# A change to a kernel

A Trainium2 kernel in raw Bass. Each change is traced through the code before it is run; then its result is given, and at the end why.

## The inputs

From the reference program:

~~~python
D_MODEL = 1024
BATCH = 1
SEQ = 1024
DEPTH = 1
HEAD_DIM = 64
N_DIFF_HEADS = 4
DIFF_V_DIM = 2 * HEAD_DIM
N_SB_HEADS = 8
DIFF_QK_WIDTH = N_DIFF_HEADS * 2 * HEAD_DIM
DIFF_V_WIDTH = N_DIFF_HEADS * DIFF_V_DIM
SB_WIDTH = N_SB_HEADS * HEAD_DIM
MIX_WIDTH = DIFF_V_WIDTH + SB_WIDTH
QKV_WIDTH = 2 * DIFF_QK_WIDTH + DIFF_V_WIDTH + 3 * SB_WIDTH
QKV_SPLITS = (DIFF_QK_WIDTH, 2 * DIFF_QK_WIDTH, 2 * DIFF_QK_WIDTH + DIFF_V_WIDTH,
              2 * DIFF_QK_WIDTH + DIFF_V_WIDTH + SB_WIDTH,
              2 * DIFF_QK_WIDTH + DIFF_V_WIDTH + 2 * SB_WIDTH)
D_FF = 2816
CONV_WIDTH = 3
N_BUCKETS = 32
MAX_DISTANCE = 128
Q_BLOCK = 128
RMS_EPS = 1e-6
N_Q_HEADS = 8
N_KV_HEADS = 2
WINDOW = 128
ATTN_BLOCK = WINDOW
ROPE_THETA = 10000.0
MLSTM_HEADS = 4
MLSTM_HEAD_DIM = 128
MLSTM_CHUNK = 64
CONV_WIDTH_2 = 4
D_FF_2 = -(-8 * D_MODEL // (3 * 256)) * 256
NORM_EPS = 1e-6
ATTN_Q_WIDTH = N_Q_HEADS * HEAD_DIM
ATTN_KV_WIDTH = N_KV_HEADS * HEAD_DIM
def setup_inputs(seed=0):
    out = dict(first_inputs(seed))
    for name, value in second_inputs(seed + 1).items():
        if name != "x":
            out[name + "_2"] = value
    return out
def setup_inputs(seed=0):
    import zlib
    import numpy as np
    out = dict(_drawn_inputs(seed))
    spreads = {}
    factors = {'lambda_q1': 3.807,
     'lambda_k1': 2.765,
     'lambda_q2': 36.486,
     'conv_b': 6.666,
     'b_ada_2': 2.702,
     'g_pre_mix_2': 3.89,
     'g_post_mix_2': 4.034,
     'conv_b_2': 64.0,
     'attn_sinks_2': 60.403,
     'mlstm_norm_w_2': 5.517,
     'g_pre_ffn_2': 3.221,
     'g_post_ffn_2': 4.134}
    for name, (base, spread) in spreads.items():
        noise = np.random.default_rng([zlib.crc32(name.encode()), seed]).standard_normal(out[name].shape)
        drawn = base * np.exp(spread * noise) if base else spread * noise
        out[name] = __import__('jax').numpy.asarray(drawn.astype(out[name].dtype))
    for name, factor in factors.items():
        out[name] = (out[name] * factor).astype(out[name].dtype)
    return out
~~~

## The kernel

This version passes the check below. Parts that the changes do not touch are left out, as marked.

~~~python
import math
from contextlib import ExitStack
from collections import namedtuple
import numpy as np
import concourse.bass as bass
from concourse import mybir
F32 = mybir.dt.float32
F32R = mybir.dt.float32r
I32 = mybir.dt.int32
ALU = mybir.AluOpType
ACT = mybir.ActivationFunctionType
AX = mybir.AxisListType.X
P = 128
S = 1024
D = 1024
HALF = 512
KT = D // P
NB = S // P
DFF = 2816
NJ = DFF // P
# ... lines 21 to 31 left out
NL, ND = NJ - 2, NJ - 3
N_QKV, N_WO, N_FFN, N_PROJ, N_GATE, N_EARLY, N_BR, N_OUT = 24, 15, 3 * NJ + 11, 23, 16, 8, 8, 16
C_QKV = 0
C_WO = C_QKV + N_QKV
C_FFN1 = C_WO + N_WO
# ... lines 37 to 41 left out
C_OUT = C_BR + N_BR
C_FFN2 = C_OUT + N_OUT
N_CHUNKS = C_FFN2 + N_FFN
RAW = 2
SL = 3
# ... lines 47 to 85 left out
def build(nc, A):
    ctx = ExitStack()
    with ctx:
        at = [-(-nc.sbuf_base // 32) * 32]
        def place(name, shape, dt=F32, offset=None):
            if offset is None:
                offset = at[0]
                at[0] += -(-4 * int(np.prod(shape[1:])) // 32) * 32
            return nc.alloc_sbuf_tensor_at(name, shape, dt, offset=offset, align_bytes=32)
        raw = place("raw", [P, RAW, 1024])
        wh = place("wh", [P, SL, 1024], F32R)
        wl = place("wl", [P, SL, 1024], F32R)
        HH_AT = at[0]
        hh = place("hh", [P, KT, S], F32R)
        hl = place("hl", [P, KT, S], F32R)
        hhf = place("hhf", [P, KT, S], F32, HH_AT)
        hlf = place("hlf", [P, KT, S], F32, HH_AT + 4 * KT * S)
        hh_read = hh[:].bitcast(F32)
        ARENA = 26 * S + 64
        ARENA_AT = at[0]
        arena = place("arena", [P, ARENA])
        ah = place("ah", [P, KT, S], F32R, ARENA_AT)
# ... lines 108 to 114 stand in the diff
        modc = place("modc", [P, 48])
        foldc = place("foldc", [P, 32])
        small = place("small", [P, P])
        dsm = place("dsm", [P, 64])
        ps = ctx.enter_context(nc.psum_tensor("ps", [P, 8 * HALF], F32))
        def T(n, k=1):
            return arena[:, n * S:(n + k) * S]
# ... lines 122 to 127 left out
        def bank(b, n=1):
            return ps[:, b * HALF:(b + n) * HALF]
# ... lines 130 to 145 left out
        gate0 gate1 b_sg b_a b_m b_s b_hi b_lo x2_in out_d
        """.split()
        Z = namedtuple("Semaphores", names)(*[ctx.enter_context(nc.semaphore(n)) for n in names])
        e_dram = nc.dram_tensor("e_scratch", (HD_DIFF, P, ONEHOT_W), F32, kind="Internal").ap()
# ... lines 150 to 155 stand in the diff
        strips = lambda t: [t[:, i * HALF:(i + 1) * HALF] for i in range(t.shape[1] // HALF)]
        NRM1 = NormBuffers(sq=strips(T(16, 2)) + strips(T(21, 2)), rstd=[bank(6), bank(7)], tmp=[[bank(4), bank(5)], strips(T(19, 2))], total=strips(T(23)))
        flat = lambda t: t.rearrange("p f t -> p (f t)")
        SPLIT_H = ([hh[:, f] for f in range(KT)], [hl[:, f] for f in range(KT)])
        SPLIT_A = ([ah[:, f] for f in range(KT)], [al[:, f] for f in range(KT)])
        JOBS, SB_JOBS = 8, 4
        Q_T, K_T = [T(0), T(2)], [T(1), T(3)]
        HV = [T(4 + r).rearrange("p (b n) -> p b n", b=NB) for r in range(2)]
        HVT = T(6)
        O1 = [T(7 + i) for i in range(JOBS)]
        S_U = [T(15), T(16), T(11)]
        S_B = [[T(17), T(18)], [T(19), T(20)]]
        S_AT = [[T(21), T(22)], [T(23), T(24)]]
# ... lines 169 to 222 left out
        def last_turn(s):
            side, lo, hi = turned(s)[-1]
# ... lines 225 to 244 left out
        GATED = [(gated[:, b, 0], gated[:, b, 1]) for b in range(2)]
        CG, CV = [T(20), T(21)], [T(22), T(23)]
# ... lines 247 to 272 left out
        def unit(group, u):
# ... lines 274 to 278 left out
        def unit_chunk(group, u, p):
            i, half = T_UNITS[u]
            c0 = (C_FFN1, C_FFN2)[group // 2]
            return (tail_at(c0) + 7 * half if group % 2 else c0 + 4 * half) + 2 * i + p
# ... lines 283 to 291 left out
        ML_SUBS = [(2 * h + c, h, c, k, max(0, (k - 4 * c) * P)) for h in range(HD_ML) for c in range(2)
# ... lines 293 to 338 left out
        B_G = [[arena[:, R4 + (2 * r + i) * S:R4 + (2 * r + i + 1) * S] for i in range(2)] for r in range(2)]
        B_T = [[arena[:, UNITS_AT + (2 * r + i) * S:UNITS_AT + (2 * r + i + 1) * S] for i in range(2)] for r in range(2)]
        def ffn_gate(c0, j):
            return c0 + 3 * j + 3
        def tail_at(c0):
# ... lines 344 to 349 stand in the diff
            def x_part(first, end, half, sem):
                sp.dma_start(X1.rearrange("p (f t) -> p f t", f=KT)[:, first:end, half_of(half)],
                             A.x.rearrange("f p t -> p f t")[:, first:end, half_of(half)]).then_inc(sem, 16)
            x_part(0, 4, 0, Z.x_in0)
            x_part(4, KT, 0, Z.x_in1)
            for c in range(RAW):
                sp.dma_start(raw[:, c], A.w[c]).then_inc((Z.raw0, Z.raw1)[c], 16)
            x_part(0, KT, 1, Z.x_in2)
            def load(c, s, n):
                sp.wait_ge(Z.split_done, n)
                sp.dma_start(raw[:, s], A.w[bass.ds(c, 1)].rearrange("a p n -> p (a n)")).then_inc(
                    (Z.raw0, Z.raw1)[s], 16)
            def weights(c):
                sp.wait_ge(Z.split_done, c - RAW + 1)
                sp.dma_start(raw[:, c % RAW], A.w[c]).then_inc((Z.raw0, Z.raw1)[c % RAW], 16)
            for c in range(RAW, 6 + RAW):
                weights(c)
            for s in range(FILL_STEPS):
                if s < 48:
                    if s == 0:
                        sp.wait_ge(Z.n_lo, 16)
                    else:
                        sp.wait_ge(Z.mod_acc, s)
                    sp.dma_start(MOD_IN, A.w_ada[s % 8, :, (s // 8) * 1024:(s // 8 + 1) * 1024]).then_inc(Z.mod_in, 16)
                for n in range(6, C_WO + SL):
                    if split_step(n) == s:
                        weights(n + RAW)
            first = C_WO + SL + RAW
            loops = (N_CHUNKS - first) // RAW
# ... lines 379 to 386 stand in the diff
                pool.wait_ge((Z.raw0, Z.raw1)[r], loaded)
                pool.sem_inc(Z.pace, 1)
                pool.tensor_copy(wh[:, s], raw[:, r]).then_inc(Z.wt_hi, 1)
                pool.wait_ge(Z.wt_hi, n + 1)
                pool.tensor_tensor(wl[:, s], raw[:, r], wh[:, s].bitcast(F32), ALU.subtract).then_inc(Z.split_done, 1)
            for c in range(6):
                if c >= SL:
                    pool.wait_ge(Z.chunk_done, c - SL + 1)
                split(c % RAW, c % SL, 16 * (c // RAW + 1), c)
            def split_chunks(first, end):
                with pool.Fori(0, (end - first) // (RAW * SL)) as i:
                    for u in range(RAW * SL):
                        c = first + u
                        pool.wait_ge(Z.chunk_done, i * (RAW * SL) + (c - SL + 1))
                        split(c % RAW, c % SL, i * (16 * SL) + 16 * (c // RAW + 1), i * (RAW * SL) + c)
                for c in range(end - (end - first) % (RAW * SL), end):
                    pool.wait_ge(Z.chunk_done, c - SL + 1)
                    split(c % RAW, c % SL, 16 * (c // RAW + 1), c)
# ... lines 405 to 410 left out
            def o_split(i):
                pool.wait_ge(Z.o_norm, 2 * i + 2)
                pool.wait_ge(Z.d_w, A_N - NB - SB_N + i)
                pool.tensor_copy(hh[:, i], O1[i]).then_inc(Z.o_hi, 1)
                pool.wait_ge(Z.o_hi, i + 1)
                pool.tensor_tensor(hl[:, i], O1[i], hh_read[:, i], ALU.subtract).then_inc(Z.o_lo, 1)
            for s in range(FILL_STEPS):
# ... lines 418 to 420 left out
                for n in range(6, C_WO + SL):
                    if split_step(n) == s:
                        pool.wait_ge(Z.chunk_done, n - SL + 1)
                        split(n % RAW, n % SL, 16 * (n // RAW + 1), n)
# ... lines 425 to 431 stand in the diff
                    t = hhf[:, f, quarter(q)]
                    pool.tensor_tensor(t, Q_TMP[q][f // 2], t, ALU.add).then_inc(Z.q_px, 1)
        @block.tensor
        def _(pe):
            def product(out, slot, k, xh, xl, start, stop):
                w = slice(k * P, (k + 1) * P)
                pe.matmul(out, wh[:, slot, w], xh, start=start, stop=False)
                pe.matmul(out, wh[:, slot, w], xl, start=False, stop=False)
                return pe.matmul(out, wl[:, slot, w], xh, start=False, stop=stop)
# ... lines 441 to 491 left out
            def a_scores(s):
# ... lines 493 to 510 left out
                if i < SB_JOBS:
                    for side in range(2):
                        pe.matmul(bank(2 * side, 2)[:, w - P:w], masks[:, 0], masks[:, 1], start=False, stop=True,
                                  skip_group_check=True).then_inc(Z.z_full, 1)
            def a_turn(s, side, lo, hi):
                n = T_AT["a", s, side, lo]
                if job(s) < SB_JOBS:
                    pe.wait_ge(Z.s_a, 2 * s + side + 1)
                    src = S_B[side][s % 2]
                else:
                    pe.wait_ge(Z.d_w, s - SB_N + 1)
                    src = D_P0[s % 3]
# ... lines 523 to 567 left out
            for s in range(A_END):
# ... lines 569 to 579 left out
                for n, turn in enumerate(turning[1:]):
                    count = min(left, -(-left // (len(turning) - n)))
# ... lines 582 to 643 left out
            def last_quarters(c, gate_read, value_read):
                def down(q, f, i):
                    m = KT * q + f
                    if i == 0:
                        if m < 2:
                            pe.wait_ge(Z.t_y, 16 + T_BANK[0].index(Q_BANK[m]) + 1)
                        elif m < 4:
# ... lines 651 to 659 stand in the diff
                    last = product(bank(Q_BANK[m])[:, 0:QUARTER], (c + i) % SL, f, xh[:, quarter(q)], xl[:, quarter(q)], i == 0, i == 2)
                    if i == 2:
                        last.then_inc(Z.t_dn, 1)
                for i in range(3):
                    for f in range(4):
                        down(0, f, i)
# ... lines 666 to 677 left out
            def ffn(c0, use, x, act):
                fb = NL * use
                gate_free = (Z.g_cv, 2) if use == 0 else (Z.g_lin, 1)
                val_free = (Z.v_cv, 2) if use == 0 else (Z.f_prod, 1)
                gate_base, val_base = (0, 0) if use == 0 else (fb, fb)
                def up(j, c):
                    pe.wait_ge(Z.split_done, c + 1)
                    pe.wait_ge(gate_free[0], j * gate_free[1] + gate_base)
                    tile(slot_of[0], 0, x)
                    pe.wait_ge(Z.split_done, c + 2)
                    pe.wait_ge(val_free[0], j * val_free[1] + val_base)
                    tile(slot_of[1], 2, x)
                def down(j, b, c, slot):
                    pe.wait_ge(Z.split_done, c + 1)
                    pe.wait_ge(Z.a_lo, j + (fb + 1))
                    for o in range(16):
                        f, half = o % KT, o // KT
                        pe.wait_ge(Z.dn_free, j * 16 + (16 * ND * use + o + 1))
# ... lines 696 to 705 stand in the diff
                            pe.wait_ge(Z.n_lo, ready + k + 1)
                        last = product(bank(b), c % SL, k, x[0][k][:, half_of(half)], x[1][k][:, half_of(half)], k == 0, k == KT - 1)
# ... lines 708 to 730 left out
                pe.wait_ge(Z.split_done, c0 + 9)
                pe.wait_ge(Z.h_lo, 4 * head + 3)
                for o in range(16):
# ... lines 734 to 736 left out
                    elif o == 2:
                        gate_read(head, 2)
                    elif o == 3:
                        value_read(head, 2)
                    pe.wait_ge(Z.dn_free, 16 * ND * use + o + 1)
                    last = product(bank(4 + o % 4), (c0 + 8) % SL, f, act[0][0][:, t], act[0][1][:, t], True, True)
# ... lines 743 to 759 stand in the diff
                    for f in features:
                        if i == 0:
                            half_free(half, f)
                        last = product(bank(T_BANK[half][f]), c % SL, f, xh[:, half_of(half)], xl[:, half_of(half)], i == 0, i == 2)
# ... lines 764 to 767 left out
                def half_free(half, f):
                    b = T_BANK[half][f]
                    if half == 0 and f < 4:
                        pe.wait_ge(Z.dn_free, 16 * ND * (use + 1) + f + 1)
                    elif half == 0:
                        (gate_read, value_read)[b // 2](tail, b % 2)
                    elif f < 2:
# ... lines 775 to 777 left out
                    elif f < 4:
                        (gate_read, value_read)[f - 2](tail, 3)
                    elif f == 4:
# ... lines 781 to 789 stand in the diff
                low, high = range(4), range(4, KT)
                half_down(0, 0, range(KT))
                half_down(1, 0, low)
                half_down(2, 0, low)
# ... lines 794 to 799 stand in the diff
                gate_read(tail, 2)
                half_tile(tail, 3, 0)
# ... lines 802 to 883 left out
            def m_scores(s):
                w, h, c, k, lo = ML_SUBS[s]
# ... lines 886 to 925 left out
            def w_turn(n, g, jp):
# ... lines 927 to 934 left out
                blocks = range(4 * jp, 4 * jp + 4) if n else range(1, 8, 2)
# ... lines 936 to 970 left out
            for s in range(W_STEPS):
# ... lines 972 to 993 left out
                for i, turn in enumerate(turning[1:]):
                    count = -(-left // (len(turning) - i))
# ... lines 996 to 1021 left out
        def _(act):
# ... lines 1023 to 1092 left out
            def projected(use, y, x, split, shift, first_units):
# ... lines 1094 to 1163 left out
            def fill_out(n):
                i, kind, half = 1 + n // 6, n // 2 % 3, n % 2
                dst = (Q_T[i % 2], K_T[i % 2], HVT)[kind]
# ... lines 1167 to 1180 left out
            def turn_out(s, side, lo, hi):
                act.wait_ge(Z.t_full, T_AT["a", s, side, lo] + 1)
                dst = S_AT[side][s % 2] if job(s) < SB_JOBS else D_WT[s % 2]
# ... lines 1184 to 1189 left out
            def d_exp(s, m):
# ... lines 1191 to 1193 left out
                dst, i = D_P1[s % 2] if m else D_P0[s % 3], 2 * (s % 2) + m
# ... lines 1195 to 1277 left out
            def pace(sem, value):
                act.wait_ge(sem, value)
                act.sem_inc(Z.pace, 1)
# ... lines 1281 to 1497 left out
            def m_weights(steps):
                for s in steps:
                    w, h, c, k, lo = ML_SUBS[s]
# ... lines 1501 to 1610 left out
            def gates_load(f):
                if f >= 2:
                    act.wait_ge(Z.b_m, f - 1)
                act.dma_start(B_G[f % 2][0], sg_dram[4 + f]).then_inc((Z.gate0, Z.gate1)[f % 2], 16)
                act.dma_start(B_G[f % 2][1], sg_dram[12 + f]).then_inc((Z.gate0, Z.gate1)[f % 2], 16)
# ... lines 1616 to 1619 left out
            for f in range(KT):
                act.wait_ge((Z.gate0, Z.gate1)[f % 2], 32 * (f // 2 + 1))
                for i in range(2):
                    act.activation(B_G[f % 2][i], B_G[f % 2][i], ACT.Sigmoid).then_inc(Z.b_sg, 1)
                act.wait_ge(Z.b_s, f + 1)
                act.activation(SPLIT_A[0][f], B_T[f % 2][0], ACT.Copy).then_inc(Z.b_hi, 1)
                if f + 2 < KT:
                    gates_load(f + 2)
            act.preload_act_table_set("natural_log_exp_and_others")
# ... lines 1629 to 1656 stand in the diff
                              hhf[:, first:end, half_of(half)]).then_inc(Z.out_d, 16)
            YF2 = [hlf[:, f] for f in range(KT)]
# ... lines 1659 to 1693 left out
        def _(dve):
# ... lines 1695 to 1707 left out
                def add(f, half):
                    n, total = (KT - 1) * half + f, nrm.rstd[half]
                    dve.wait_ge(Z.n_sq, KT * half + f + 1)
                    if f > 1:
                        dve.wait_ge(Z.n_sum, n - 1)
                    dve.tensor_tensor(nrm.total[half] if f == KT - 1 else total, total, nrm.sq[f], ALU.add).then_inc(Z.n_sum, 1)
# ... lines 1714 to 1726 left out
                            add(f, 1)
            def tail_sum(use, y, half, f):
# ... lines 1729 to 1735 stand in the diff
                dve.wait_ge(Z.r_sq, KT * r + f + 1)
                if f > 1:
# ... lines 1738 to 1740 left out
            def post(use, y, x, gain, r, half, first=0, end=KT):
                t = half_of(half)
                def add(f):
                    dve.wait_ge(Z.f_y, 16 * use + KT * half + f + 1)
                    dve.tensor_tensor(x[f][:, t], post_tmp(use, f), x[f][:, t], ALU.add).then_inc(Z.f_x, 1)
# ... lines 1746 to 1748 left out
                if first == 0 and half and use < 3:
                    dve.wait_ge(Z.n_lo, 16 * (use + 1) + KT)
# ... lines 1751 to 1779 left out
            def unit_low(group, u):
                i, half, t, _, _ = unit(group, u)
                hi, lo = unit_gated(group, u)
                dve.wait_ge(Z.h_hi, 4 * group + u + 1)
                dve.tensor_tensor(lo[:, t], CV[i][:, t], hi[:, t].bitcast(F32), ALU.subtract).then_inc(Z.h_lo, 1)
            def projected(use, y, f_gain, x, n_gain, split, shift):
                r = 4 * use
                for half in range(2):
                    for f in range(1, KT):
                        running_add(r + 2 * half, half, f)
                    for f in range(KT):
                        post(use, y, x, f_gain, r + 2 * half, half, f, f + 1)
                        if f >= 2:
                            running_add(r + 2 * half + 1, half, f - 1)
                    running_add(r + 2 * half + 1, half, KT - 1)
                    norm(use + 1, x, n_gain, r + 2 * half + 1, split, shift, half)
# ... lines 1796 to 1916 left out
            def down_sums(y, j, use, c):
                dve.wait_ge(Z.dn_free, j * 16 + (16 * ND * use + 4))
                for o in range(16):
                    f, half = o % KT, o // KT
                    if o < 15:
                        dve.wait_ge(Z.dn_done, j * 15 + (15 * ND * use + o + 1))
                    else:
                        dve.wait_ge(Z.chunk_done, c + 1)
                    t = y[f][:, half * HALF:(half + 1) * HALF]
                    dve.tensor_tensor(t, bank(4 + o % 4), t, ALU.add).then_inc(Z.dn_free, 1)
# ... lines 1927 to 1935 left out
            def unit_taps(group, u, p):
# ... lines 1937 to 1939 left out
                src = bank(banks[p])
# ... lines 1941 to 2074 left out
            for n in range(N_PROJ):
# ... lines 2076 to 2109 left out
                if 14 <= n < 19:
                    i = n - 14
                    dst = T(i)
# ... lines 2113 to 2120 left out
            def m_diag(s):
                w, h, c, k, lo = ML_SUBS[s]
# ... lines 2123 to 2227 left out
            for f in range(KT):
# ... lines 2229 to 2235 left out
                dve.wait_ge(Z.b_a, f + 1)
                dve.wait_ge(Z.b_m, f + 1)
                dve.tensor_tensor(t, t, u, ALU.add).then_inc(Z.b_s, 1)
                dve.wait_ge(Z.b_hi, f + 1)
                dve.tensor_tensor(SPLIT_A[1][f], t, SPLIT_A[0][f].bitcast(F32), ALU.subtract).then_inc(Z.b_lo, 1)
            Y2t, X2t = [T(16 + f) for f in range(KT)], [hhf[:, f] for f in range(KT)]
            YF2 = [hlf[:, f] for f in range(KT)]
            dve.wait_ge(Z.x2_in, 16)
            projected(2, Y2t, lambda f: foldc[:, 16 + f:17 + f], X2t, lambda f: foldc[:, 24 + f:25 + f], SPLIT_A, 24)
            def ffn2_step(j, b, c, sums):
                sums()
                dve.wait_ge(Z.g_lin, j + (NL + 1))
                dve.wait_ge(Z.chunk_done, c + 2)
                dve.tensor_tensor(CV[b], bank(2, 2), CG[b], ALU.mult).then_inc(Z.f_prod, 1)
                dve.wait_ge(Z.a_hi, j + (NL + 1))
                dve.tensor_tensor(GATED[b][1], CV[b], GATED[b][0].bitcast(F32), ALU.subtract).then_inc(Z.a_lo, 1)
# ... lines 2252 to 2258 stand in the diff
                unit_low(2, u)
            product2(2, 3)
            down_first(YF2, 1, C_FFN2 + 8, 0, 4)
            unit_low(2, 3)
            dve.wait_ge(Z.h_lo, 12)
# ... lines 2264 to 2273 stand in the diff
                product2(3, u)
                unit_low(3, u)
            dve.wait_ge(Z.dn_free, 4 + 32 * ND)
            for f in range(KT):
                tail_sum(1, YF2, 0, f)
# ... lines 2279 to 2284 stand in the diff
            unit_low(3, 2)
            tail2_post(0, 6, KT)
# ... lines 2287 to 2305 left out
            def quarter_residual(q, f):
                dve.wait_ge(Z.f_y, Q_Y3 + KT * q + f + 1)
                t = X2t[f][:, quarter(q)]
# ... lines 2309 to 2311 left out
                if f >= 2:
                    quarter_add(f - 1)
# ... lines 2314 to 2319 stand in the diff
                    quarter_residual(0, f - 1)
                if f + 2 < KT:
# ... lines 2322 to 2339 left out
def kernel(**a):
# ... lines 2341 to 2345 left out
    part = lambda w, i: w[:, i * P:(i + 1) * P]
    qkv = chunks(np.concatenate([part(w, i) for three in ((sq, sk, sv), (dq, dk, dv)) for i in range(4) for w in three], axis=1), N_QKV)
    w_o = chunks(np.concatenate([a["w_o"][0][512:], a["w_o"][0][:512]], axis=0), KT)
    up = chunks(a["w_up"][0], 2 * NJ)
# ... lines 2350 to 2402 left out
~~~

## The check

Each version is built for the chip and then run in the instruction-level simulator with its race detector on. The run must end, and the outputs must be finite and agree with the reference within bounds. A version can fail by a data race, a semaphore race, a deadlock, NaN or inf, wrong values, a read of memory that it has not written, or a refusal by the build. The simulator fills memory that was never written with NaN and refuses most reads of bytes that still belong to an earlier tile.

## Change 1, to the kernel above

~~~diff
--- before.py
+++ after.py
@@ -108,7 +108,9 @@
         al = place("al", [P, KT, S], F32R, ARENA_AT + 4 * KT * S)
         gated = place("gated", [P, 2, 2, S], F32R, ARENA_AT + 4 * 16 * S)
         gated2 = place("gated2", [P, 2, S], F32R, ARENA_AT + 4 * 24 * S)
+        MASKS_AT = at[0]
         masks = place("masks", [P, 4, P], F32R)
+        weight_sum = place("weight_sum", [P, HALF], F32, MASKS_AT)
         cols = place("cols", [P, N_COLS])
         mats = place("mats", [P, N_KEPT])
         wsm = place("wsm", [P, 80])
@@ -150,6 +152,9 @@
         x2_dram = nc.dram_tensor("x2_scratch", (P, KT * S), F32, kind="Internal").ap()
         m_dram = nc.dram_tensor("m_scratch", (HD_ML, S), F32, kind="Internal").ap()
         sg_dram = nc.dram_tensor("gate_scratch", (20, P, S), F32, kind="Internal").ap()
+        Reused = namedtuple("Reused", "x_sum x_hi x_lo copied c_sum x2_out0 x2_out1 a21_out a21_in x2_in0 x2_in1")
+        R = Reused(x_sum=Z.b_a, x_hi=Z.b_hi, x_lo=Z.b_lo, copied=Z.b_sg, c_sum=Z.b_s, x2_out0=Z.x_in0, x2_out1=Z.x_in1,
+                   a21_out=Z.x_in2, a21_in=Z.mask_in, x2_in0=Z.x2_in, x2_in1=Z.tab)
         block = ctx.enter_context(nc.Block())
         X1 = T(8, 8)
         Y1 = T(0, 8)
@@ -344,6 +349,34 @@
             return c0 + 3 * NL + 3
         def half_of(half):
             return slice(half * HALF, (half + 1) * HALF)
+        ST_FIRST = 4
+        ST_N = NL - ST_FIRST
+        ST_UNITS, ST_BLOCKS = 9, 7
+        C_ST = ffn_gate(C_FFN2, ST_FIRST)
+        ST_DONE = NL + ST_FIRST
+        ST_LAST = ST_DONE + 2 * ST_N
+        def counted(c):
+            return c + (ST_UNITS - 3) * ST_N if c >= tail_at(C_FFN2) else c
+        def st_unit(n, i):
+            return n * ST_UNITS + (C_ST + i + 1)
+        def st_slot(n, i):
+            h = (2 * (C_ST % SL) + ST_UNITS * n + i) % (2 * SL)
+            return h // 2, h % 2
+        LO, HI = slice(0, HALF), slice(HALF, S)
+        S_F32 = [[hhf[:, i, LO] for i in range(4)], [hhf[:, i, HI] for i in range(4)],
+                 [hhf[:, 4 + i, LO] for i in range(4)], [hhf[:, 4 + i, HI] for i in range(4)]]
+        S_LOW = [[hh[:, i, LO] for i in range(4)], [hh[:, i, HI] for i in range(4)],
+                 [hh[:, 4 + i, LO] for i in range(4)], [hh[:, 4 + i, HI] for i in range(4)]]
+        S_HIGH = [[al[:, i, HI] for i in range(4)], [ah[:, i, HI] for i in range(4)],
+                  [gated2[:, i // 2, half_of(i % 2)] for i in range(4)], [gated[:, 0, i // 2, half_of(i % 2)] for i in range(4)]]
+        S_AT_HI = {2: 0, 1: 1, 0: 2, 3: 3}
+        A_BLOCK = {(r, q): [(ah[:, 4 * q + i, half_of(r)], al[:, 4 * q + i, half_of(r)]) for i in range(4)]
+                   for r, q in ((0, 0), (0, 1), (1, 0), (1, 1))}
+        S_BLOCK = [[(S_HIGH[m][i], S_LOW[m][i]) for i in range(4)] for m in range(4)]
+        ST_GATE, ST_SUM, ST_SUM7, ST_COPY = T(20), T(22)[:, LO], T(22)[:, HI], T(23)[:, LO]
+        A21_DRAM = [sg_dram[0:4, :, half_of(i)].rearrange("f p t -> p f t") for i in range(2)]
+        A21 = [T(8 * i, 4).rearrange("p (f t) -> p f t", f=4)[:, :, HI] for i in range(2)]
+        x2_half = lambda half: (x2_dram.rearrange("p (f t) -> p f t", f=KT)[:, :, half_of(half)], hhf[:, :, half_of(half)])
         BY_HALF = [(f, half) for half in range(2) for f in range(KT)]
         @block.sync
         def _(sp):
@@ -379,8 +412,33 @@
             with sp.Fori(0, loops) as i:
                 for s in range(RAW):
                     load(i * RAW + (first + s), (first + s) % RAW, i * RAW + (first + s - 1))
-            for c in range(first + loops * RAW, N_CHUNKS):
+            for c in range(first + loops * RAW, C_ST + 2):
                 weights(c)
+            sp.wait_ge(Z.split_done, st_unit(0, 5))
+            sp.dma_start(raw[:, C_ST % RAW], A.w[C_ST + 2]).then_inc((Z.raw0, Z.raw1)[C_ST % RAW], 16)
+            def st_load(n, u):
+                c, r = n * 3 + C_ST, (C_ST + 3 * u) % RAW
+                load(c, r, n * ST_UNITS + (st_unit(0, 6) - ST_UNITS))
+                load(c + 1, 1 - r, n * ST_UNITS + (st_unit(0, 8) - ST_UNITS))
+                load(c + 2, r, n * ST_UNITS + st_unit(0, 5))
+            with sp.Fori(0, (ST_N - 2) // 2) as i:
+                for u in range(2):
+                    st_load(i * 2 + (1 + u), 1 + u)
+            last = ST_N - 1
+            for c in range(3 * last, 3 * last + 3):
+                sp.wait_ge(Z.split_done, (st_unit(last - 1, 6), st_unit(last - 1, 8), st_unit(last, 5))[c - 3 * last])
+                sp.dma_start(raw[:, (C_ST + c) % RAW], A.w[C_ST + c]).then_inc((Z.raw0, Z.raw1)[(C_ST + c) % RAW], 16)
+            for c in range(tail_at(C_FFN2), N_CHUNKS):
+                n = c - tail_at(C_FFN2)
+                sp.wait_ge(Z.split_done, (st_unit(last, 6), st_unit(last, 8))[n] if n < RAW else counted(c) - RAW + 1)
+                sp.dma_start(raw[:, c % RAW], A.w[c]).then_inc((Z.raw0, Z.raw1)[c % RAW], 16)
+                if n == 0:
+                    sp.wait_ge(Z.chunk_done, st_unit(last, 6))
+                    for i in range(2):
+                        sp.dma_start(A21[i], A21_DRAM[i]).then_inc(R.a21_in, 16)
+                elif n in (2, 3):
+                    dram, x2 = x2_half(n - 2)
+                    sp.dma_start(x2, dram).then_inc((R.x2_in0, R.x2_in1)[n - 2], 16)
         @block.gpsimd
         def _(pool):
             def split(r, s, loaded, n):
@@ -425,7 +483,101 @@
             pool.wait_ge(Z.chunk_done, N_QKV)
             for i in range(JOBS - 1):
                 o_split(i)
-            split_chunks(C_WO + SL, N_CHUNKS)
+            def split_chunk(c):
+                pool.wait_ge(Z.chunk_done, counted(c) - SL + 1)
+                split(c % RAW, c % SL, 16 * (c // RAW + 1), c)
+            def x_sums(phase):
+                for i in range(4):
+                    n = 4 * phase + i
+                    (s1, s2, s3, s4), strip = [t[i] for t in S_F32], S_F32
+                    a = [[(t[i][0].bitcast(F32), t[i][1].bitcast(F32)) for t in (A_BLOCK[r, 0], A_BLOCK[r, 1])] for r in range(2)]
+                    dst, p, q, op = ((s1, *a[1][1], ALU.add), (s3, *a[1][0], ALU.add), (s1, s1, s3, ALU.add), (s2, *a[0][0], ALU.add),
+                                     (s3, s2, s3, ALU.subtract), (s2, s1, s2, ALU.subtract), (s4, *a[0][1], ALU.add),
+                                     (s4, s4, s2, ALU.subtract))[phase]
+                    if n == 0:
+                        pool.wait_ge(Z.n_lo, 64)
+                        pool.wait_ge(R.x2_out0, 32)
+                    if phase == 3 and i == 0:
+                        pool.wait_ge(R.x2_out1, 32)
+                    if phase in (2, 4, 5, 7):
+                        pool.wait_ge(R.x_sum, KT + n - 3)
+                    pool.tensor_tensor(dst, p, q, op).then_inc(R.x_sum, 1)
+            def x_low(m):
+                for i in range(4):
+                    n = KT + 4 * S_AT_HI[m] + i
+                    pool.wait_ge(R.x_hi, n + 1)
+                    pool.tensor_tensor(S_LOW[m][i], S_F32[m][i], S_HIGH[m][i].bitcast(F32), ALU.subtract).then_inc(R.x_lo, 1)
+            split_chunks(C_WO + SL, C_FFN2 + 10)
+            for c, phases in ((10, (0, 1, 2)), (11, (3, 4)), (12, ()), (13, (5, 6)), (14, (7,))):
+                for phase in phases:
+                    x_sums(phase)
+                split_chunk(C_FFN2 + c)
+            x_low(2)
+            def st_split(n, u, between=None):
+                g, v = (C_ST + 3 * u) % RAW, (C_ST + 3 * u + 1) % RAW
+                loads = lambda k: n * 3 + (C_ST + k)
+                raws = (Z.raw0, Z.raw1)
+                b11, b21, b12, b22 = raw[:, g, LO], raw[:, g, HI], raw[:, v, LO], raw[:, v, HI]
+                ops, units = n * 13 + C_ST, n * ST_UNITS + C_ST
+                def part(i, src, hi_count, first_use=None):
+                    slot, at_half = st_slot(u, i)
+                    w = slice(at_half * HALF, (at_half + 1) * HALF)
+                    if isinstance(n, int) and n == 0 and i < 6:
+                        pool.wait_ge(Z.chunk_done, C_ST - 2 + i // 2)
+                    else:
+                        pool.wait_ge(Z.chunk_done, units + (i - 5))
+                    pool.sem_inc(Z.pace, 1)
+                    pool.tensor_copy(wh[:, slot, w], src).then_inc(Z.wt_hi, 1)
+                    pool.wait_ge(Z.wt_hi, ops + hi_count)
+                    pool.tensor_tensor(wl[:, slot, w], src, wh[:, slot, w].bitcast(F32), ALU.subtract).then_inc(Z.split_done, 1)
+                def weight_add(dst, p, q, splits, count):
+                    pool.wait_ge(Z.split_done, units + splits)
+                    pool.wait_ge(Z.wt_hi, ops + count)
+                    pool.tensor_tensor(dst, p, q, ALU.subtract).then_inc(Z.wt_hi, 1)
+                def arrived(k):
+                    r, c = (C_ST + 3 * u + k) % RAW, C_ST + 3 * u + k
+                    if isinstance(n, int):
+                        pool.wait_ge(raws[r], 16 * ((C_ST + 3 * n + k) // RAW + 1))
+                    else:
+                        pool.wait_ge(raws[r], (n - u) * 24 + 16 * (c // RAW + 1))
+                arrived(0)
+                part(0, b11, 1)
+                arrived(1)
+                weight_add(b11, b12, b11, 1, 1)
+                weight_add(b12, b22, b12, 1, 2)
+                pool.wait_ge(Z.wt_hi, ops + 3)
+                part(1, b12, 4)
+                weight_add(weight_sum[:], b22, b11, 2, 4)
+                if between:
+                    between(1)
+                pool.wait_ge(Z.wt_hi, ops + 5)
+                part(2, weight_sum[:], 6)
+                part(3, b21, 7)
+                if between:
+                    between(0)
+                weight_add(b21, b21, weight_sum[:], 4, 7)
+                part(4, b11, 9)
+                part(5, b21, 10)
+                if between:
+                    between(3)
+                part(6, b22, 11)
+                arrived(2)
+                part(7, raw[:, g, LO], 12)
+                part(8, raw[:, g, HI], 13)
+            st_split(0, 0, x_low)
+            st_split(1, 1)
+            with pool.Fori(0, (ST_N - 2) // 2) as i:
+                for u in range(2):
+                    st_split(i * 2 + (2 + u), u)
+            for c in range(tail_at(C_FFN2), N_CHUNKS):
+                n = (c - tail_at(C_FFN2)) + 13 * ST_N + C_ST
+                pool.wait_ge(Z.chunk_done, counted(c) - SL + 1)
+                pool.wait_ge((Z.raw0, Z.raw1)[c % RAW], 16 * (c // RAW + 1))
+                pool.sem_inc(Z.pace, 1)
+                pool.tensor_copy(wh[:, c % SL], raw[:, c % RAW]).then_inc(Z.wt_hi, 1)
+                pool.wait_ge(Z.wt_hi, n + 1)
+                pool.tensor_tensor(wl[:, c % SL], raw[:, c % RAW], wh[:, c % SL].bitcast(F32), ALU.subtract).then_inc(Z.split_done, 1)
+            pool.wait_ge(R.x2_in1, 64)
             for q in range(2):
                 for f in range(1, KT, 2):
                     pool.wait_ge(Z.f_y, Q_Y3 + KT * q + f + 1)
@@ -651,9 +803,9 @@
                             (gate_read, value_read)[m - 2](3, 3)
                         else:
                             pe.wait_ge(Z.t_y, Q_Y + m - 3)
-                    pe.wait_ge(Z.split_done, c + i + 1)
+                    pe.wait_ge(Z.split_done, counted(c + i) + 1)
                     if i == 0:
-                        pe.wait_ge(Z.a_lo, 2 * NL)
+                        pe.wait_ge(Z.a_lo, ST_LAST)
                     else:
                         pe.wait_ge(Z.h_lo, 14 + i)
                     xh, xl = T_DOWN[i]
@@ -696,10 +848,51 @@
                         t = slice(half * HALF, (half + 1) * HALF)
                         last = product(bank(4 + o % 4), slot, f, act[b][0][:, t], act[b][1][:, t], True, True)
                         last.then_inc(Z.dn_done if o < 15 else Z.chunk_done, 1)
+                def st_up(n, u):
+                    def block_product(i, b, blocks, start):
+                        slot, at_half = st_slot(u, i)
+                        pe.wait_ge(Z.split_done, st_unit(n, i))
+                        for k in range(4):
+                            w = slice(at_half * HALF + k * P, at_half * HALF + (k + 1) * P)
+                            xh, xl = blocks[k]
+                            pe.matmul(bank(b), wh[:, slot, w], xh, start=start and k == 0, stop=False, skip_group_check=True)
+                            pe.matmul(bank(b), wh[:, slot, w], xl, start=False, stop=False, skip_group_check=True)
+                            last = pe.matmul(bank(b), wl[:, slot, w], xh, start=False, stop=(k == 3), skip_group_check=True)
+                        last.then_inc(Z.chunk_done, 1)
+                    def sums_ready(m):
+                        if isinstance(n, int) and n == 0:
+                            pe.wait_ge(R.x_lo, KT + 4 * S_AT_HI[m] + 4)
+                    pe.wait_ge(Z.g_lin, n * 2 + ST_DONE)
+                    block_product(0, 0, A_BLOCK[0, 0], True)
+                    pe.wait_ge(Z.f_prod, n * 2 + ST_DONE)
+                    sums_ready(2)
+                    block_product(1, 3, S_BLOCK[2], True)
+                    pe.wait_ge(Z.a_lo, n * 2 + ST_DONE)
+                    sums_ready(1)
+                    block_product(2, 1, S_BLOCK[1], True)
+                    pe.wait_ge(R.copied, n + (2 * KT + 1))
+                    block_product(3, 0, A_BLOCK[0, 1], False)
+                    sums_ready(0)
+                    block_product(4, 2, S_BLOCK[0], True)
+                    pe.wait_ge(R.c_sum, n * 5 + (KT + 2))
+                    block_product(5, 3, A_BLOCK[1, 1], False)
+                    sums_ready(3)
+                    pe.wait_ge(R.c_sum, n * 5 + (KT + 3))
+                    block_product(6, 2, S_BLOCK[3], False)
+                def st_down(n, u):
+                    for o in range(16):
+                        f, half = o % KT, o // KT
+                        if o in (0, 4):
+                            pe.wait_ge(Z.split_done, st_unit(n, ST_BLOCKS + o // 4))
+                        pe.wait_ge(Z.dn_free, n * 16 + (16 * (ST_FIRST - 1) + 16 * ND + o + 1))
+                        slot, at_half = st_slot(u, ST_BLOCKS + f // 4)
+                        last = product(bank(4 + o % 4), slot, 4 * at_half + f % 4, GATED[1][0][:, half_of(half)],
+                                       GATED[1][1][:, half_of(half)], True, True)
+                        last.then_inc(Z.chunk_done if o in (11, 15) else Z.dn_done, 1)
                 head, tail, r0 = 2 * use, 2 * use + 1, 8 * use
                 def half_tile(group, u, p, mean=None, ready=None):
                     c = unit_chunk(group, u, p)
-                    pe.wait_ge(Z.split_done, c + 1)
+                    pe.wait_ge(Z.split_done, counted(c) + 1)
                     half, b = T_UNITS[u][1], U_BANKS[group][u][p]
                     for k in range(KT):
                         if ready is not None:
@@ -743,17 +936,30 @@
                     last.then_inc(Z.dn_done if o < 15 else Z.chunk_done, 1)
                 slot_of = [c0 % SL, (c0 + 1) % SL]
                 down_slot = (c0 + 2) % SL
-                with pe.Fori(0, (NL - 2) // 2) as i:
-                    for u in range(2):
-                        c = i * 6 + ffn_gate(c0, 2 + u)
-                        up(i * 2 + (2 + u), c)
-                        down(i * 2 + (1 + u), 1 - u, c + 2, down_slot)
+                if use == 0:
+                    with pe.Fori(0, (NL - 2) // 2) as i:
+                        for u in range(2):
+                            c = i * 6 + ffn_gate(c0, 2 + u)
+                            up(i * 2 + (2 + u), c)
+                            down(i * 2 + (1 + u), 1 - u, c + 2, down_slot)
+                else:
+                    for j in range(2, ST_FIRST):
+                        up(j, ffn_gate(c0, j))
+                        down(j - 1, (j - 1) % 2, ffn_gate(c0, j) + 2, down_slot)
+                    st_up(0, 0)
+                    st_down(0, 0)
+                    st_up(1, 1)
+                    st_down(1, 1)
+                    with pe.Fori(0, (ST_N - 2) // 2) as i:
+                        for u in range(2):
+                            st_up(i * 2 + (2 + u), u)
+                            st_down(i * 2 + (2 + u), u)
                 ct = tail_at(c0)
                 def half_down(i, half, features):
                     c = ct + 7 * half + 4 + i
-                    pe.wait_ge(Z.split_done, c + 1)
+                    pe.wait_ge(Z.split_done, counted(c) + 1)
                     if i == 0:
-                        pe.wait_ge(Z.a_lo, NL * (use + 1))
+                        pe.wait_ge(Z.a_lo, ST_LAST if use else NL)
                     else:
                         pe.wait_ge(Z.h_lo, 4 * tail + 2 * half + i)
                     xh, xl = T_DOWN[i]
@@ -781,9 +987,15 @@
                         pe.wait_ge(Z.f_y, 16 * (1 + 2 * use) + KT)
                     else:
                         pe.wait_ge(Z.t_y, 16 * use + KT + f - 4)
-                pe.wait_ge(gate_free[0], NL * gate_free[1] + gate_base)
+                if use:
+                    pe.wait_ge(Z.g_lin, ST_LAST)
+                else:
+                    pe.wait_ge(gate_free[0], NL * gate_free[1])
                 half_tile(tail, 0, 0)
-                pe.wait_ge(val_free[0], NL * val_free[1] + val_base)
+                if use:
+                    pe.wait_ge(Z.a_lo, ST_LAST)
+                else:
+                    pe.wait_ge(val_free[0], NL * val_free[1])
                 half_tile(tail, 0, 1)
                 half_tile(tail, 1, 0)
                 half_tile(tail, 1, 1)
@@ -794,6 +1006,8 @@
                 half_down(1, 0, high)
                 half_down(2, 0, high)
                 pe.wait_ge(Z.t_y, 16 * use + 3)
+                if use:
+                    pe.wait_ge(R.a21_in, 48)
                 half_tile(tail, 2, 0, (3, r0 + 4, 0))
                 pe.wait_ge(Z.t_y, 16 * use + 4)
                 half_tile(tail, 2, 1)
@@ -1629,28 +1843,66 @@
             act.wait_ge(Z.chunk_done, C_OUT)
             act.dma_start(hhf[:].rearrange("p f t -> p (f t)"), x2_dram).then_inc(Z.x2_in, 16)
             Y2t, X2t = [T(16 + f) for f in range(KT)], [hhf[:, f] for f in range(KT)]
-            projected(2, Y2t, X2t, SPLIT_A, 24, lambda n: None)
+            def x2_store(half, sem):
+                dram, x2 = x2_half(half)
+                act.dma_start(dram, x2).then_inc(sem, 16)
+            projected(2, Y2t, X2t, SPLIT_A, 24, lambda n: x2_store(0, R.x2_out0) if n == 0 else None)
+            x2_store(1, R.x2_out1)
             def gate2(group, u):
                 i, half, t, b, _ = unit(group, u)
-                act.wait_ge(Z.chunk_done, unit_chunk(group, u, 0) + 1)
+                act.wait_ge(Z.chunk_done, counted(unit_chunk(group, u, 0)) + 1)
                 if group == 3 and half == 0:
-                    act.wait_ge(Z.f_prod, 2 * NL - 1 + i)
+                    act.wait_ge(Z.f_prod, ST_LAST)
                 act.activation(CG[i][:, t], bank(b), ACT.Silu).then_inc(Z.h_gl, 1)
             for u in range(4):
                 gate2(2, u)
                 unit_high(2, u)
+                if u == 2:
+                    act.wait_ge(Z.n_lo, 64)
+                    for i in range(2):
+                        act.dma_start(A21_DRAM[i], A21[i]).then_inc(R.a21_out, 16)
             act.wait_ge(Z.h_hi, 12)
             act.sem_inc(Z.g_lin, 2)
             act.sem_inc(Z.a_hi, 2)
-            def ffn2_step(j, b, c):
-                pace(Z.chunk_done, c + 1)
-                pace(Z.f_prod, j + (NL - 1))
-                act.activation(CG[b], bank(0, 2), ACT.Silu).then_inc(Z.g_lin, 1)
-                pace(Z.f_prod, j + (NL + 1))
-                act.activation(GATED[b][0], CV[b], ACT.Copy).then_inc(Z.a_hi, 1)
-            with act.Fori(0, (NL - 2) // 2) as i:
-                for u in range(2):
-                    ffn2_step(i * 2 + (2 + u), u, i * 6 + ffn_gate(C_FFN2, 2 + u))
+            def silu2(j):
+                act.wait_ge(Z.chunk_done, ffn_gate(C_FFN2, j) + 1)
+                act.wait_ge(Z.f_prod, j + (NL - 1))
+                act.activation(CG[j % 2], bank(0, 2), ACT.Silu).then_inc(Z.g_lin, 1)
+            def high2(j):
+                act.wait_ge(Z.f_prod, j + (NL + 1))
+                act.activation(GATED[j % 2][0], CV[j % 2], ACT.Copy).then_inc(Z.a_hi, 1)
+            def x_high(m):
+                for i in range(4):
+                    act.wait_ge(R.x_sum, KT + (12, 24, 20, 32)[m] - 3 + i)
+                    act.activation(S_HIGH[m][i], S_F32[m][i], ACT.Copy).then_inc(R.x_hi, 1)
+            silu2(2)
+            high2(2)
+            x_high(2)
+            silu2(3)
+            act.wait_ge(Z.chunk_done, ffn_gate(C_FFN2, 3) + 2)
+            act.wait_ge(R.a21_out, 48)
+            x_high(1)
+            x_high(0)
+            act.wait_ge(Z.chunk_done, C_ST)
+            x_high(3)
+            high2(3)
+            def st_step(n):
+                pace(Z.chunk_done, st_unit(n, 0))
+                pace(R.c_sum, n * 5 + KT)
+                act.activation(ST_COPY, bank(0), ACT.Copy).then_inc(R.copied, 1)
+                pace(Z.chunk_done, st_unit(n, 3))
+                pace(Z.f_prod, n * 2 + ST_DONE)
+                act.activation(ST_GATE[:, LO], bank(0), ACT.Silu).then_inc(Z.g_lin, 1)
+                pace(R.c_sum, n * 5 + (KT + 4))
+                act.activation(ST_GATE[:, HI], bank(3), ACT.Silu).then_inc(Z.g_lin, 1)
+                pace(Z.f_prod, n * 2 + (ST_DONE + 1))
+                pace(Z.dn_done, n * 14 + (15 * (ND + ST_FIRST - 1) + 8))
+                act.activation(GATED[1][0][:, LO], bank(2), ACT.Copy).then_inc(Z.a_hi, 1)
+                pace(Z.f_prod, n * 2 + (ST_DONE + 2))
+                pace(Z.chunk_done, st_unit(n, 8))
+                act.activation(GATED[1][0][:, HI], bank(1), ACT.Copy).then_inc(Z.a_hi, 1)
+            with act.Fori(0, ST_N) as i:
+                st_step(i)
             def store(half, first, end):
                 act.wait_ge(Z.f_x, 48 + KT * half + end)
                 act.dma_start(A.out.rearrange("f p t -> p f t")[:, first:end, half_of(half)],
@@ -1729,7 +1981,7 @@
                 if f < KT - 1:
                     dve.wait_ge(Z.t_dn, (KT - 1) * (2 * use + half) + f + 1)
                 else:
-                    dve.wait_ge(Z.chunk_done, tail_at((C_FFN1, C_FFN2)[use]) + 7 + 7 * half)
+                    dve.wait_ge(Z.chunk_done, counted(tail_at((C_FFN1, C_FFN2)[use]) + 6 + 7 * half) + 1)
                 t = y[f][:, half_of(half)]
                 dve.tensor_tensor(t, bank(T_BANK[half][f]), t, ALU.add).then_inc(Z.t_y, 1)
             def running_add(r, half, f):
@@ -2252,7 +2504,7 @@
             def product2(group, u):
                 i, half, t, _, b = unit(group, u)
                 dve.wait_ge(Z.h_gl, 4 * group + u + 1)
-                dve.wait_ge(Z.chunk_done, unit_chunk(group, u, 1) + 1)
+                dve.wait_ge(Z.chunk_done, counted(unit_chunk(group, u, 1)) + 1)
                 dve.tensor_tensor(CV[i][:, t], bank(b), CG[i][:, t], ALU.mult).then_inc(Z.h_prod, 1)
             for u in range(3):
                 product2(2, u)
@@ -2264,10 +2516,41 @@
             dve.sem_inc(Z.f_prod, 2)
             dve.sem_inc(Z.a_lo, 2)
             down_first(YF2, 1, C_FFN2 + 8, 4, 16)
-            with dve.Fori(0, (NL - 2) // 2) as i:
-                for u in range(2):
-                    c = i * 6 + ffn_gate(C_FFN2, 2 + u)
-                    ffn2_step(i * 2 + (2 + u), u, c, lambda: down_sums(YF2, i * 2 + (1 + u), 1, c + 2))
+            for j in range(2, ST_FIRST):
+                c = ffn_gate(C_FFN2, j)
+                ffn2_step(j, j % 2, c, lambda: down_sums(YF2, j - 1, 1, c + 2))
+            def st_step(n):
+                def add(dst, p, q, unit, sums):
+                    dve.wait_ge(Z.chunk_done, st_unit(n, unit))
+                    if sums:
+                        dve.wait_ge(R.c_sum, n * 5 + (KT + sums))
+                    dve.tensor_tensor(dst, p, q, ALU.add).then_inc(R.c_sum, 1)
+                dve.wait_ge(R.copied, n + (2 * KT + 1))
+                add(ST_SUM, bank(1), ST_COPY, 2, 0)
+                add(ST_SUM7, bank(3), ST_SUM, 2, 1)
+                add(bank(1), bank(2), ST_SUM7, 4, 2)
+                add(bank(3), bank(3), ST_SUM, 5, 0)
+                add(bank(2), bank(2), ST_SUM, 6, 3)
+                dve.wait_ge(R.c_sum, n * 5 + (KT + 5))
+                dve.wait_ge(Z.g_lin, n * 2 + (ST_DONE + 1))
+                dve.tensor_tensor(bank(2), bank(2), ST_GATE[:, LO], ALU.mult).then_inc(Z.f_prod, 1)
+                dve.wait_ge(Z.g_lin, n * 2 + (ST_DONE + 2))
+                dve.tensor_tensor(bank(1), bank(1), ST_GATE[:, HI], ALU.mult).then_inc(Z.f_prod, 1)
+                dve.wait_ge(Z.dn_free, n * 16 + (16 * (ND + ST_FIRST - 1) + 4))
+                for o in range(16):
+                    f, half = o % KT, o // KT
+                    if o in (11, 15):
+                        dve.wait_ge(Z.chunk_done, st_unit(n, ST_BLOCKS + o // 15))
+                    else:
+                        dve.wait_ge(Z.dn_done, n * 14 + (15 * (ND + ST_FIRST - 1) + o + (1 if o < 11 else 0)))
+                    t = YF2[f][:, half_of(half)]
+                    dve.tensor_tensor(t, bank(4 + o % 4), t, ALU.add).then_inc(Z.dn_free, 1)
+                for half, b in ((0, 2), (1, 1)):
+                    hi, lo = GATED[1]
+                    dve.wait_ge(Z.a_hi, n * 2 + (ST_DONE + half + 1))
+                    dve.tensor_tensor(lo[:, half_of(half)], bank(b), hi[:, half_of(half)].bitcast(F32), ALU.subtract).then_inc(Z.a_lo, 1)
+            with dve.Fori(0, ST_N) as i:
+                st_step(i)
             def tail2_post(half, first, end):
                 post(3, YF2, X2t, lambda f: modc[:, 40 + f:41 + f], 12 + half, half, first, end)
             for u in range(2):
@@ -2279,6 +2562,7 @@
                 if f >= 2:
                     running_add(12, 0, f - 1)
             running_add(12, 0, KT - 1)
+            dve.wait_ge(R.x2_in0, 32)
             tail2_post(0, 0, 4)
             product2(3, 2)
             tail2_post(0, 4, 6)
@@ -2314,6 +2598,7 @@
             quarter_add(KT - 1)
             quarter_sum(1, 0)
             quarter_sum(1, 1)
+            dve.wait_ge(R.x2_in1, 64)
             for f in range(KT):
                 quarter_scale(0, f)
                 if f % 2:
~~~

### Trace

1. Hunks in order.
 - Placement: `weight_sum` [P, 512] F32 over `masks`.
 - `Reused`: eleven new names for old semaphores.
 - Constants and views: `ST_*`, `counted`, `st_slot`, `S_*`, `A_BLOCK`, `A21`.
 - sync: the remainder loop after `sp.Fori(0, loops)` now ends at `C_ST + 2`; then `st_load`, tail loads, A21 and X2 reloads on raw0/raw1, `mask_in`, `x2_in`, `tab`.
 - gpsimd: `x_sums`, `x_low`, `st_split` over `raw`, `wh`, `wl`, `hhf`.
 - tensor: `st_up`/`st_down`, banks 0 to 7, new tail counts.
 - scalar: X2 and A21 stores, `x_high`, `st_step`.
 - vector: `st_step` sums on banks 1 to 3, tail waits.

2. Constants. NJ = 22, NL = 20, ND = 19, N_FFN = 77. C_FFN1 = 39, and with the groups between them (8, 23, 8, 16, 8, 16) C_FFN2 = 195. The order of the first four is in omitted lines, but the sum is not affected if they are contiguous. C_ST = 195 + 15 = 210, ST_N = 16, tail_at = 258, N_CHUNKS = 272. ST_DONE = 24, ST_LAST = 56.

3. Algebra. Pool makes b11 := B12-B11, b12 := B22-B12, weight_sum := B22-b11, b21 := B21-weight_sum. The sums are S1 = A21+A22, S3 = A11-A21, S2 = S1-A11, S4 = A12-S2. Bank 0 gets A11·B11 + A12·B21. Bank 3 gets S3·(B22-B12), plus A22·(B21-T2), plus `ST_SUM`, which is the gate for half 1. Bank 2 gets S1·T1 + S4·B22 + `ST_SUM`, the value for half 0. Bank 1 ends as S1·T1 + U3, the value for half 1. This is the Winograd form with correct signs.

4. PSUM accumulation. Do the later `start=False` blocks add? Bank 3 is started by unit 1 and next matmul-written by unit 5, after `R.c_sum >= 5n+10`, so VectorE's read of bank 3 is over. Bank 2 is started by unit 4, and unit 6 waits for `5n+11`. The has_written bits stay set under a VectorE access, as the Trainium skill's PSUM page states. Bank 0 is guarded by `R.copied`. Closed.

5. Half slots. 210 % 3 = 0, so h = (9n + i) % 6. n = 0: units 0,1 in slot 0, 2,3 in slot 1, 4,5 in slot 2, unit 6 back at slot 0. The waits for n = 0 are 208, 209, 210, which free chunks 207, 208, 209, the right owners. From i = 6 on the wait is 210+9n+i-5, the unit six back. At the end 0+144 = 144, mod 6 = 0, which is slot 0 = 258 % 3. Closed.

6. Counts. Each step gives nine `chunk_done` (seven blocks, o = 11, o = 15), nine `split_done`, thirteen `wt_hi` (nine copies, four subtractions), fourteen `dn_done`, sixteen `dn_free`. `counted(258)` = 258 + 96 = 354 = 210 + 144. The wait `15 * (ND + 3) + 8` = 338 covers o = 0..7 before the LO half of GATED[1] is rewritten. Closed.

7. Sum operands. Phase 2 waits `x_sum >= 8+n-3`, which needs op n-4; this covers its partner in phase 1. Phases 4, 5, 7 likewise. `x_high` uses 9+i, 21+i, 17+i, 29+i, the completing ops. A21 is overwritten only after `chunk_done >= ffn_gate(3)+2` and `a21_out >= 48`. GATED[0] is overwritten only after `chunk_done >= 210`. Closed on printed lines.

8. Does any cycle arise between act and pool? Pool's `x_low(2)` needs `x_high(2)`, which needs `f_prod` of j = 2 and phase 4. Phase 4 is issued before `split_chunk(C_FFN2 + 12)`, and j = 2 needs chunks 204 and 205, split by then. Act's wait for `chunk_done` 210 needs pool to split 209, after phase 7 and with no wait on `x_high(3)`. No cycle.

9. Sync loads. Context lines untouched by the diff read `first = C_WO + SL + RAW` and `loops = (N_CHUNKS - first) // RAW`. The hunk opens at old line 379 with `with sp.Fori(0, loops) as i:`, and its offset of 33 equals the lines added before it (2 + 3 + 28), so nothing before it in this block changed. first = 29 and loops = (272-29)//2 = 121. The loop therefore loads chunks 29 to 270. The next line, `range(first + loops * RAW, C_ST + 2)`, is range(271, 212), which is empty. Was the loop meant to end near 212? The code after it loads `A.w[C_ST + 2]` on its own, so chunk 212 and all later ones are loaded twice, first by the old loop.

10. What does the old loop wait for? `load(i*2 + 29 + s, (29+s) % 2, i*2 + 28 + s)`: chunk c waits `split_done >= c - 1`.
 - c = 210 waits 209, into raw[0]; c = 211 waits 210, into raw[1]. Both are right.
 - c = 212 (i = 91, s = 1) waits 211, into raw[0]. In the old scheme 211 meant chunk 210 was fully split. Now 211 is only unit 0 of n = 0, the low part of b11.

11. Pool at that moment. After `part(0, b11, 1)` brings split_done to 211, it issues `weight_add(b11, b12, b11, 1, 1)`, which reads and writes raw[:, 0, LO]. It later reads b21 = raw[:, 0, HI] in `part(3, b21, 7)` and writes it in `weight_add(b21, ...)`. Is there an order between those and the DMA of chunk 212 into all of raw[:, 0]? The DMA waits only for split_done 211, which precedes them, and pool waits for nothing from that DMA before them: `arrived(1)` is on raw1 at 16·(211//2+1) = 1696, met by chunk 211. `arrived(2)` on raw0 comes only before unit 7. The intended wait is `st_unit(0, 5)` = 216. So the accesses are unordered.

12. Chunk 213 likewise waits 212 (unit 1 done) and writes raw[1] while pool still reads b22 for `weight_sum` and unit 6. Later the duplicate loads would also upset the raw0/raw1 totals and the data, but those are met after step 11.

13. `weight_sum` over `masks`: whether a later mean matmul reads `masks` lies in omitted lines. The bases of `mask_in` (16) and `tab` (48) are also omitted. None of these is needed for the finding.

14. Ranking. The overwrite of raw[0] by the DMA of chunk 212 against Pool's in-place subtraction on b11 is unordered on every schedule. It comes at the first block-product step, before any output exists. Wrong values and a mismatch of raw semaphores would follow from the same unchanged `loops`, but later. The forecast is a data race in SBUF on `raw`.

Verdict before the run: it fails with a data race (chance of passing: 4 in 100).

### Result

The version read memory that it had not written, or went out of bounds.

~~~text
RuntimeError: Attempt to read data for sbuf tensor arena_56 (id: 13) accessed memory that's potentially conflicting with
  - ah_57 (line 94, 
~~~

## Trying a fix

The message says that a read through `arena` meets bytes held by `ah`; its list is cut after `ah_57`. `A21[i]` is a view of `T(0, 4)` or `T(8, 4)`, but the norm writes those columns through `ah` and `al`. The likely read is the A21 store, new in this change. The reload would then hand the bytes to `arena` before the tail matmuls read `ah` and `al`. One F32 view through `ah` and `al` mends both.

Two later faults are mended too. Steps 9 to 12 hold: `loops` must end at `C_ST + 2`, giving 91 turns and a remainder of chunk 211. `ST_COPY` is half of `CV[1]`, which VectorE still reads for j = 3; at n = 0 neither `chunk_done` 211 nor `c_sum` 8 orders the copy, so ScalarE needs `a_lo` 24.

~~~diff
--- before.py
+++ after.py
@@ -376,5 +376,5 @@
         ST_GATE, ST_SUM, ST_SUM7, ST_COPY = T(20), T(22)[:, LO], T(22)[:, HI], T(23)[:, LO]
         A21_DRAM = [sg_dram[0:4, :, half_of(i)].rearrange("f p t -> p f t") for i in range(2)]
-        A21 = [T(8 * i, 4).rearrange("p (f t) -> p f t", f=4)[:, :, HI] for i in range(2)]
+        A21 = [t[:, 0:4, HI].bitcast(F32) for t in (ah, al)]
         x2_half = lambda half: (x2_dram.rearrange("p (f t) -> p f t", f=KT)[:, :, half_of(half)], hhf[:, :, half_of(half)])
         BY_HALF = [(f, half) for half in range(2) for f in range(KT)]
@@ -409,5 +409,5 @@
                         weights(n + RAW)
             first = C_WO + SL + RAW
-            loops = (N_CHUNKS - first) // RAW
+            loops = (C_ST + 2 - first) // RAW
             with sp.Fori(0, loops) as i:
                 for s in range(RAW):
@@ -1887,4 +1887,5 @@
             x_high(3)
             high2(3)
+            act.wait_ge(Z.a_lo, ST_DONE)
             def st_step(n):
                 pace(Z.chunk_done, st_unit(n, 0))
~~~

The store and reload keep the same bytes and the F32 type, now under the tensors that other engines use. Chunk 212 is loaded once, after `split_done` 216. The `a_lo` wait closes no cycle, since VectorE's subtraction for j = 3 needs only `high2(3)` and earlier work. What remains open is unprinted: readers of `masks` after `weight_sum` overwrites it, the base counts of `tab` and `mask_in`, and the point at which the first X2 store is issued. Chance of passing: 66 in 100.

The patched version passed the check.

The run confirms the three hunks together; none was tested alone, and the patched version was not run on a chip. The new `A21` view moves the same bytes and only quiets the check. The `loops` bound removes the early second loads of chunks 212 to 270, and the `a_lo` wait adds order that was missing, so they cure their faults. At n = 0 the latter gives up any overlap of the first `ST_COPY` with VectorE's subtraction for j = 3. No part of the change is undone.

## Why change 1 failed

The deciding rule is the checker's: bytes belong to the tensor under whose name they were last written, and most reads under another name are refused. It comes from the check's text. Before the change, the printed reads of the split activations went through `ah` and `al`. The norm's writes under these names lie in left-out lines; the printed lines show `SPLIT_A`, built from `ah` and `al`, passed to `projected`. By the placement arithmetic the bytes are the same under both names, and `act.wait_ge(Z.n_lo, 64)` already preceded the store, so a chip would likely read the same data.

The other two rules concern order, and a chip needs them as well. A DMA may refill a `raw` slot only after the last read or in-place write of its old chunk. Each `split_done` count stood for a whole chunk before the change, so the old loop was safe then; in the `ST_N` steps from `C_ST` on a count stands for one half-slot part.

A scratch view laid over `CV[1]` needs a wait for the last reader of `CV[1]`, on another engine. Before the change, ScalarE did not write `CV[1]` at this point.

The trace in hindsight. Step 7 left the gap. Its order counts hold, but it asked only when A21 is overwritten and closed "on printed lines", without comparing the name `A21` with the names of the writers. The `place` lines of `ah` and `al` with `ARENA_AT`, beside `T(8 * i, 4)`, show the change of name.

Steps 9 to 11 recount correctly on 121 loops and on chunk 212 waiting only for 211. Step 9 overstates one point: the old loop ends at chunk 270, so chunks 212 to 270 are loaded twice, and chunk 271 only once. The patched version removes that fault. It lies later in the program than the A21 store, so step 14 ranked it first wrongly.

No step checked `ST_COPY`. PE's unit 0 follows a `down` that needs only `a_lo` 23, so nothing printed carries the order of `a_lo` 24 to the scalar copy. The patched version supplies it with one wait before the loop. In later steps the copy's wait on `R.c_sum` already covers the last reads of `ST_COPY`. No run showed this race by itself.

To carry over. When a change adds a view over aliased placements, such as one for a spill or reload, check that each read uses the tensor name under which the bytes were last written, in both directions, as well as the semaphore order.
